# A change to a kernel

A Trainium2 kernel in raw Bass. Each change is traced through the code before it is run; then its result is given, and at the end why.

## The inputs

From the reference program:

~~~python
D_MODEL = 1024
BATCH = 1
SEQ = 256
DEPTH = 1
HG_HEADS = 4
HG_DK = 128
HG_DV = 128
HG_KEY_WIDTH = HG_HEADS * HG_DK
HG_WIDTH = HG_HEADS * HG_DV
HG_CHUNK = 64
MB_HEADS = 8
MB_DH = 64
MB_WIDTH = MB_HEADS * MB_DH
MB_BLOCK = 256
MB_TOPK = 3
MB_QCHUNK = 16
REL_BUCKETS = 32
REL_MAX_DIST = 128
N_GROUPS = 4
EXPERTS_PER_GROUP = 8
N_EXPERTS = N_GROUPS * EXPERTS_PER_GROUP
TOP_K = 2
EXPERT_HIDDEN = 512
MOE_BLOCK = 128
DN_ALPHA = (2.0 * DEPTH) ** 0.25
DN_BETA = (8.0 * DEPTH) ** -0.25
NORM_EPS = 1e-5
IN_SIZES = (HG_KEY_WIDTH, HG_KEY_WIDTH, HG_WIDTH, HG_WIDTH, MB_WIDTH, MB_WIDTH, MB_WIDTH, D_MODEL, D_MODEL)
IN_COLS = sum(IN_SIZES)
DEPTH_2 = 2
FOX_HEADS = 8
FOX_HEAD_DIM = 64
DIFF_HEADS = 4
DIFF_HEAD_DIM = 64
DIFF_V_DIM = 2 * DIFF_HEAD_DIM
FOX_WIDTH = FOX_HEADS * FOX_HEAD_DIM
DIFF_WIDTH = DIFF_HEADS * DIFF_V_DIM
MIX_WIDTH = FOX_WIDTH + DIFF_WIDTH
D_FF = 2816
Q_BLOCK = 128
ROPE_THETA = 10000.0
FFN_RES_WEIGHT = 0.5
IN_COLS_2 = int(sum(IN_SPLITS))
def setup_inputs(seed=0):
    out = dict(first_inputs(seed))
    for name, value in second_inputs(seed + 1).items():
        if name != "x":
            out[name + "_2"] = value
    return out
def setup_inputs(seed=0):
    import zlib
    import numpy as np
    out = dict(_drawn_inputs(seed))
    spreads = {}
    factors = {'lb_logits': 3.875,
     'hg_norm_g': 2.798,
     'rel_bias': 3.114,
     'b_group': 4.058,
     'b_expert': 4.35,
     'ffn1_norm_2': 4.287,
     'lambda_q1_2': 4.528,
     'diff_subln_2': 17.005,
     'ffn2_norm_2': 5.815,
     'final_norm_2': 7.493,
     'mix_norm_2': 2.973,
     'lambda_q2_2': 3.714,
     'lambda_k2_2': 3.305}
    for name, (base, spread) in spreads.items():
        noise = np.random.default_rng([zlib.crc32(name.encode()), seed]).standard_normal(out[name].shape)
        drawn = base * np.exp(spread * noise) if base else spread * noise
        out[name] = __import__('jax').numpy.asarray(drawn.astype(out[name].dtype))
    for name, factor in factors.items():
        out[name] = (out[name] * factor).astype(out[name].dtype)
    return out
~~~

## The kernel

This version passes the check below. Parts that the changes do not touch are left out, as marked.

~~~python
import math
from contextlib import ExitStack
import numpy as np
import concourse.bass as bass
from concourse import mybir
F32 = mybir.dt.float32
F32R = mybir.dt.float32r
I32 = mybir.dt.int32
ALU = mybir.AluOpType
ACT = mybir.ActivationFunctionType
AX = mybir.AxisListType
P = 128
T = 256
TT = T // P
D = 1024
KB = D // P
# ... lines 17 to 20 left out
DH = 64
BUCKETS = 32
MAX_DIST = 128
GROUPS = 4
PER_GROUP = 8
EXPERTS = GROUPS * PER_GROUP
ROUTED = GROUPS + EXPERTS
# ... lines 28 to 33 left out
NEG = -1e30
PER_SLOT = 24
SLOT = PER_SLOT * P
RING = 8
# ... lines 38 to 44 left out
FIRST_SLOTS = 16 + 6
EXPERT_SLOTS = 4
MOE_SLOTS = EXPERTS * EXPERT_SLOTS
WIN = 32
# ... lines 49 to 61 left out
ROUTER_AT = 8 * P
# ... lines 63 to 65 left out
SEEN = (slice(0, P), slice(P, 3 * P))
CONSTS = {"ident": P, "ones": P, "tri": P, "tri_strict": P, "band": SUB * SUB,
# ... lines 68 to 70 left out
PARAMS = {"b_in": T_BLOCKS, "lb": 8, "hg_g": 4, "ln1_g": 8, "ln1_b": 8, "ln2_g": 8, "ln2_b": 8,
          "rel": 8, "final": 8, "layers": LAYERS * 29}
LAYER_PARAMS = {"ffn1": 8, "mix": 8, "ffn2": 8, "subln": 1, "lam": 4}
ROWS = {"b_router": ROUTED}
# ... lines 75 to 80 left out
PAIRS = KB // 2
# ... lines 82 to 90 left out
    n = i // 3
    return n if n < V_FIRST else n + V_SLOTS
def quarter_at(n):
    return 4 + n // 4, n % 4
BAND_AT = [quarter_at(n) for n in (4, 5, 9, 10, 13, 15, 16, 18, 19, 24, 25, 28, 31, 32, 35, 36)]
AB_AT, OUT_AT = 16, 64
MOE_RING = (0, 1, 6, 7, 5, 3, 4, 2)
EXPERT_SETS = 3
ROUNDS = EXPERTS // EXPERT_SETS
LAST_EXPERTS = EXPERTS % EXPERT_SETS
FIRST_FULL = [len(range(i, FIRST_SLOTS, FIRST_RAW)) if i < FIRST_RAW else 0 for i in range(len(PLACES))]
LAYER_FULL = [n + (ROUNDS if i < EXPERT_SLOTS else 0) for i, n in enumerate(FIRST_FULL)]
FIRST_SPLIT = FIRST_SLOTS - 1
FIRST_H = KB + PAIRS + 2 + KB
class Chain:
    def __init__(self, eng, sem):
# ... lines 107 to 111 left out
    def mark(self, instruction):
        instruction.then_inc(self.sem, 1)
        self.n += 1
# ... lines 115 to 121 left out
def program(nc, x_in, first_w, moe_w, layer_w, consts_in, late_in, iota_in, params_in, rows_in, b_v_in, out):
    ctx = ExitStack()
    with ctx:
        def sb(name, shape, dt=F32):
            return ctx.enter_context(nc.sbuf_tensor(name, shape, dt))
        def overlaid(name, shape, before, parts, after):
# ... lines 128 to 136 left out
        def S(name):
            if name not in sems:
                sems[name] = ctx.enter_context(nc.semaphore(name))
            return sems[name]
        c_at, c_n = offsets(CONSTS)
        late_at, late_n = offsets(LATE)
        p_at, p_n = offsets(PARAMS)
# ... lines 144 to 146 left out
        params = sb("params", [P, p_n])
# ... lines 148 to 150 left out
        x_t = sb("x_t", [P, KB, T])
        h_t = sb("h_t", [P, KB, T])
# ... lines 153 to 156 left out
        probs_t = sb("probs_t", [P, 2, TT, T])
# ... lines 158 to 193 left out
        band_p = h_t[:, :, :].rearrange("p (r h) t -> p r h t", r=2)
        attended = sq[:, 4:8, :]
        band_rows = stat[:, 0, :]
        hg_scores = h_t[:, 0:6, :].rearrange("p n t -> p (n t)").rearrange("p (h n t) -> p h n t", h=4, n=3)
        wide = h_t[:, :, :].rearrange("p n (d t) -> p n d t", d=SUB)
        bias_row = probs_t[0:8, 0, :, :].rearrange("p a t -> p (a t)")
        AREA_SLOTS = EXPERT_SLOTS * SLOT
        iota, picked = area[:, AREA_SLOTS:AREA_SLOTS + WINDOWS * P], area[:, AREA_SLOTS + WINDOWS * P:AREA_SLOTS + 10 * P]\
            .rearrange("p (s n) -> p s n", s=2)
        after_sums = sq[:, :, :].rearrange("p k t -> p (k t)")
        share, picked_t, y = (after_sums[:, i * T:(i + 1) * T].rearrange("p (s n) -> p s n", s=2) for i in range(3))
# ... lines 205 to 210 stand in the diff
                       "late": (late_n,)}, AREA - SPLIT)
        qk, od, ncum = three["qk"], three["od"], three["ncum"]
        partner = h_t
        gated, hidden = three["ffn"][:, 0:2, :], three["ffn"][:, 2:4, :]
        pair_t = (probs_t[:, :, :, :].rearrange("p u j t -> p u (j t)"),
# ... lines 216 to 218 left out
        ps = [ctx.enter_context(nc.psum_tensor(f"bank{i}", [P, 512], F32)) for i in range(8)]
        ring_full = [S(f"ring_full{i}") for i in range(RING)]
# ... lines 221 to 231 left out
        def first_raw(n):
            return ring[:, PLACES[n % FIRST_RAW], :]
# ... lines 234 to 238 left out
        def first_slot_used(eng, n):
            if n < AB_AT:
                eng.wait_ge(S("slot_used"), n + 1)
            elif n < AB_AT + 2:
                eng.wait_ge(S("ab_done"), 3 * (n - AB_AT + 1))
            elif n % 2 == AB_AT % 2:
                eng.wait_ge(S("slot_used"), AB_AT + (n - AB_AT) // 2)
            else:
                eng.wait_ge(S("wide_done"), n - AB_AT - 1)
# ... lines 248 to 298 left out
            return lo_first[:, place, :] if place < 2 else lo_last[:, place - 5, :]
        def hi_of(q):
            return w_hi[:, q % HI_BUFS, :]
        part_a, part_b = slice(0, PART_A * P), slice(PART_A * P, SLOT)
        EXPERT_SLOT_USED = ("expert_slot0_used", "expert_slot1_used", "expert_slot2_used", "down_done")
        def settled(eng):
            eng.sem_inc(S("waits_passed"), 1)
        layer_full = [S(f"layer_full{i}") for i in range(len(PLACES))]
        moe_full = ring_full + layer_full[:EXPERT_SLOTS]
        def moe_slot(m):
            return ring[:, MOE_RING[m], :] if m < RING else area[:, (m - RING) * SLOT:(m - RING + 1) * SLOT]
        def moe_fills(m):
            return 16 * FIRST_FULL[m - RING] if m >= RING else 0
        diff_stat = ffs[:, 3, 0, :]
        first_bias = negb_tile[:, 4:12]
        ones, ident = const("ones"), const("ident")
        seen = probs[:, :, :, :].rearrange("p u j t -> p u (j t)")[:, :, 0:3 * P]
        seen_t = probs_t[:, :, :, :].rearrange("p u j t -> p u (j t)")[:, :, 0:3 * P]
        block = ctx.enter_context(nc.Block())
        @block.sync
        def _(sp):
            def fill(m, src):
                sp.dma_start(moe_slot(m), src).then_inc(moe_full[m], 16)
            def slot_of(w, at):
                return w[bass.ds(at, 1)].rearrange("a p n -> (a p) n")
            sp.dma_start(x_t[:], x_in).then_inc(S("x_loaded"), 16)
            for n in range(FIRST_SLOTS):
                if n == 1:
                    sp.dma_start(params[:], params_in).then_inc(S("params_loaded"), 16)
                    sp.dma_start(rows[:], rows_in).then_inc(S("tables_loaded"), 16)
                    sp.dma_start(b_v, b_v_in).then_inc(S("tables_loaded"), 16)
                    sp.dma_start(consts[:], consts_in).then_inc(S("tables_loaded"), 16)
# ... lines 331 to 341 stand in the diff
            def refill(done, held, source):
                before = sp.value_load(meta[0:1, bass.ds(EXPERTS + done + 1, 1)], min_val=1,
                                       max_val=EXPERTS + ASSIGNED // WIN)
                for i in range(EXPERT_SLOTS):
                    sp.wait_ge(S(EXPERT_SLOT_USED[i]), before)
                    fill(EXPERT_SLOTS * held + i, source(i))
            with sp.Fori(0, ROUNDS - 1) as turn:
                for held in range(EXPERT_SETS):
                    done = EXPERT_SETS * turn + held
                    refill(done, held, lambda i: slot_of(moe_w, EXPERT_SLOTS * (done + EXPERT_SETS) + i))
            for held in range(LAST_EXPERTS):
                done = EXPERTS - LAST_EXPERTS - EXPERT_SETS + held
                refill(done, held, lambda i: moe_w[EXPERT_SLOTS * (done + EXPERT_SETS) + i])
            before = sp.value_load(meta[0:1, 2 * EXPERTS - 1:2 * EXPERTS], min_val=1,
                                   max_val=EXPERTS + ASSIGNED // WIN)
            sp.wait_ge(S("down_done"), before)
            settled(sp)
            for q in range(LAYERS * LAYER_SLOTS):
                at = q % len(PLACES)
                if q == len(PLACES) - 1:
                    sp.wait_ge(S("moe_done"), 1)
                elif q >= len(PLACES):
                    slot_consumed(sp, q - len(PLACES))
                sp.dma_start(ring[:, PLACES[at], :], layer_w[q]).then_inc(layer_full[at], 16)
                layer, n = divmod(q - len(PLACES), LAYER_SLOTS)
                for i in PARTNERS_AFTER.get(n - MIX_AT, ()):
                    pair = slice(2 * i, 2 * i + 2)
                    sp.wait_ge(S("qk_read"), PAIRED * layer + i + 1)
                    for b in range(P // 32):
                        to, of = slice(32 * b, 32 * b + 32), slice(32 * (b ^ 1), 32 * (b ^ 1) + 32)
                        sp.dma_start(partner[to, pair, :], qk[of, pair, :]).then_inc(partner_landed[i % 2], 16)
            for p in range(PAIRS):
                pair = slice(2 * p, 2 * p + 2)
                sp.wait_ge(S("h_made"), 2 * p + 2)
                sp.dma_start(out[:, pair, :], h_t[:, pair, :]).then_inc(S("stored"), 16)
            sp.wait_ge(S("stored"), 16 * PAIRS)
        @block.gpsimd
        def _(pool):
            own = Chain(pool, S("pool_own"))
            pool.memset(h_t[:], 0.0).then_inc(S("band_p_zero"), 1)
# ... lines 382 to 399 left out
            def normalised(layer, n):
                pool.wait_ge(S("pair_recip_ready"), 8 * layer + n + 1)
                first = 2 * (n % 2)
                for unit in (first, first + 1):
# ... lines 404 to 406 left out
                    if n < 4 and unit == first:
                        own.mark(m)
# ... lines 409 to 418 left out
            def front_folded(n):
                pool.wait_ge(S("x_updates"), PAIRS * (n - 1) + 2)
                pool.tensor_tensor(h_t[:, 0:2, :], x_t[:, 0:2, :], x_t[:, 2:4, :], ALU.add)\
                    .then_inc(S("x_by_pool"), 1)
            def scaled(layer, f):
                for c in range(CHUNKS):
                    n = CHUNKS * (2 * layer + f) + c
                    pool.wait_ge(S("silu_done"), n + 1)
# ... lines 427 to 440 stand in the diff
                own.mark(pool.tensor_tensor(x_t[:, pair, :], h_t[:, pair, :], by, ALU.mult))
            own.wait()
            for k in range(KB):
                m = pool.tensor_scalar(x_t[:, k, :], x_t[:, k, :], param("ln1_b", k), None, ALU.add)
            m.then_inc(S("x_by_pool"), 1)
            front_folded(2)
            pool.wait_ge(S("x_updates"), 2 * PAIRS)
            pool.dma_start(three["late"], late_in).then_inc(S("late_loaded"), 16)
            for layer in range(LAYERS):
                squares_folded(3 * layer + 1)
                scaled(layer, 0)
# ... lines 452 to 455 left out
                scaled(layer, 1)
        @block.tensor
        def _(pe):
            def half(bank, i, parts=P):
                return ps[bank][0:parts, i * T:(i + 1) * T]
# ... lines 461 to 466 left out
            def folded_sums(n):
                keep_clock(7)
                pe.wait_ge(S("folded"), 2 * n - 1)
                for b in range(2):
                    last = pe.matmul(half(0, 0), ones, h_t[:, b, :], start=b == 0, stop=b == 1)
                last.then_inc(S("sum_ready"), 1)
                keep_clock(11)
                pe.wait_ge(S("folded"), 2 * n)
                for j in range(TT):
                    for b in range(2):
                        last = pe.matmul(ps[1][:, j:j + 1], sq[:, b, j * P:(j + 1) * P], ones[:, 0:1],
                                         start=b == 0, stop=b == 1)
                last.then_inc(S("sum_ready"), 1)
                spread_factor(1, n)
            def keep_clock(n, bank=3):
                for _ in range(n):
                    pe.matmul(half(bank, 0), ident, consts[:, 0:T], start=True, stop=True)
# ... lines 484 to 487 left out
            def score(n):
# ... lines 489 to 492 left out
                for j in range(TT):
                    for unit in range(2):
                        rows_of = slice(DH * unit, DH * (unit + 1))
                        last = pe.matmul(ps[2 + unit][:, SEEN[j]], mq[rows_of, n, j * P:(j + 1) * P],
                                         mk[rows_of, n, 0:(j + 1) * P], start=True, stop=True)
                last.then_inc(S("score_done"), 1)
            def turn(n):
# ... lines 500 to 502 left out
                for unit in range(2):
                    for i in range(3):
                        last = pe.transpose(ps[6 + unit][:, i * P:(i + 1) * P],
                                            seen[:, 2 * (n % 2) + unit, i * P:(i + 1) * P], ident)
                last.then_inc(S("turned"), 1)
            def values(n):
# ... lines 509 to 514 left out
                for i in range(TT):
                    for unit in range(2):
                        at = 512 + (2 * n + unit) * DH
                        last = pe.matmul(ps[5][DH * unit:DH * (unit + 1), i * P:T], vtok[:, i, at:at + DH],
                                         seen_t[:, unit, i * T:(i + 1) * T - i * P], start=i == 0, stop=i == TT - 1,
                                         skip_group_check=True)
                last.then_inc(S("o_ready"), 1)
            pe.wait_ge(S("x_loaded"), 16)
            def diagonal(d):
                pe.wait_ge(S("band_p_ready"), d + 1)
                for h in range(HG_HEADS):
                    last = pe.matmul(ps[4][WIN * h:WIN * (h + 1), 0:T], const("one_row")[:, WIN - 1 - d:2 * WIN - 1 - d],
                                     band_p[:, d % 2, h, :], start=d == 0, stop=d == SUB - 1)
                last.then_inc(S("band_done"), 1)
            def turn_band():
                pe.wait_ge(S("band_rows_ready"), 1)
                for j in range(TT):
                    last = pe.transpose(ps[4][:, j * P:(j + 1) * P], band_rows[:, j * P:(j + 1) * P], ident)
                last.then_inc(S("band_turned"), 1)
            def level(m):
# ... lines 535 to 540 left out
                for h in range(HG_HEADS):
                    if m == 3:
                        last = pe.matmul(ps[7][:, h * P:(h + 1) * P], k_hg[:, h, 0:P], q_hg[:, h, P:T],
                                         start=True, stop=True)
                    for j in range(TT if m < 3 else 0):
                        late_t = q_hg[:, h, j * P:(j + 1) * P].rearrange("p (c two l) -> p c two l", two=2, l=n)[:, :, 1, :]
                        at = (2 * h + j) * (P // 2)
                        last = pe.matmul(ps[(2, 3, 6)[m]][:, at:at + P // 2].rearrange("p (c l) -> p c l", l=n),
                                         k_hg[:, h, j * P:(j + 1) * P], late_t, start=True, stop=True)
                last.then_inc(S("level_done"), 1)
            def hg_out():
# ... lines 552 to 554 left out
                for h in range(HG_HEADS):
# ... lines 556 to 558 left out
                    last = pe.matmul(ps[bank][:, h % 2 * T + P:(h % 2 + 1) * T], vtok[:, 1, h * P:(h + 1) * P],
                                     hg_scores[:, h, 2, :], start=False, stop=True, skip_group_check=True)
                last.then_inc(S("hg_o_ready"), 1)
            def hg_sums():
                pe.wait_ge(S("hg_sq_ready"), 1)
                for n in range(HG_HEADS * TT):
                    last = pe.matmul(ps[3][:, n:n + 1], sq[:, n // 2, n % 2 * P:(n % 2 + 1) * P], ones[:, 0:1],
                                     start=True, stop=True)
                last.then_inc(S("hg_sum_ready"), 1)
            def hg_factors():
                pe.wait_ge(S("factor_ready"), 1)
                for n in range(HG_HEADS * TT):
                    last = pe.matmul(ps[6 + n // 4][:, n % 4 * P:(n % 4 + 1) * P],
                                     diff_stat[:, n:n + 1].to_broadcast([P, P]), ident, start=True, stop=True)
                last.then_inc(S("factor_spread"), 1)
# ... lines 574 to 613 left out
            def column_block(u, side, i, out_ap):
                n, at = slot_of_block(i), i % 3 * KB
                if n == 0:
                    pe.wait_ge(layer_full[0], 16)
# ... lines 618 to 679 left out
            for j in range(3, KB):
                if j % 3 == 0:
                    pe.wait_ge(S("lo_a_ready"), AB_AT + j // 3)
                if j >= 4:
                    pe.wait_ge(S("mixed_ready"), j - 3)
                ab_side(j, 0)
                ab_side(j, 1).then_inc(S("ab_done"), 1)
            def out_block(j, k):
                i = OUT_AT + j * KB
                n, at = AB_AT + i // PER_SLOT, (i % PER_SLOT + k) * P
                return product(half(4 + j // 2, j % 2), first_hi(n)[:, at:at + P], first_lo(n)[:, at:at + P],
                               wide_hi(k), wide_lo(k), k == 0 and j % 2 == 0, k == KB - 1, skip_group_check=True)
# ... lines 692 to 700 left out
            for j in range(2, KB):
# ... lines 702 to 704 left out
                    pe.wait_ge(S("lo_a_ready"), AB_AT + 5)
                for k in range(KB):
                    last = out_block(j, k)
                if j % 2:
                    last.then_inc(S("wide_done"), 1)
# ... lines 710 to 719 stand in the diff
                return first_raw(FIRST_SLOTS - 1)[:, at:at + ROUTED]
            for k in range(KB):
                pe.matmul(ps[3][:, 400:400 + ROUTED], param("ln1_b", k).to_broadcast([P, P]), router(k),
# ... lines 723 to 729 stand in the diff
                for j in range(TT):
# ... lines 731 to 752 stand in the diff
            pe.matmul(ps[3][:, 0:EXPERTS], strict, assigned[:, 0, :], start=True, stop=True)
            pe.matmul(ps[3][:, EXPERTS:2 * EXPERTS], ones, assigned[:, 0, :], start=True, stop=False)
            pe.matmul(ps[3][:, EXPERTS:2 * EXPERTS], strict, assigned[:, 1, :], start=False, stop=True)
            pe.matmul(ps[3][0:EXPERTS, P:2 * P], assigned[:, 0, :], ones, start=True, stop=False)
            pe.matmul(ps[3][0:EXPERTS, P:2 * P], assigned[:, 1, :], ones, start=False, stop=True)\
                .then_inc(S("counts_done"), 1)
            keep_clock(1, 0)
# ... lines 760 to 766 left out
            def combine(start, told=None):
                for side in range(2):
                    for g in range(GROUP):
                        rows_of = slice(WIN * g, WIN * (g + 1))
                        m = pe.matmul(half(4 + g, side), y[rows_of, side, :], share_t[rows_of, :],
                                      start=start and side == 0, stop=True, skip_group_check=True)
                        if told and side:
                            m.then_inc(S(told), 1)
            def expert_weights(n0, at, turn):
                m = n0 + at // SLOT
                if at % SLOT < D:
                    pe.wait_ge(moe_full[m], moe_fills(m) + 16 + 16 * turn)
                    settled(pe)
# ... lines 780 to 782 left out
            combine(True)
            pe.wait_ge(S("meta_ready"), 1)
            def expert(turn, held):
                packed = pe.value_load(meta[0:1, bass.ds(EXPERT_SETS * turn + held, 1)], min_val=1,
                                       max_val=16 * (EXPERTS + ASSIGNED // WIN) + WINDOWS)
                before, passes = packed // 16, packed % 16
                n0 = EXPERT_SLOTS * held
                with pe.Fori(0, passes) as w:
                    pe.wait_ge(S("select_ready"), before + w + 1)
                    settled(pe)
                    for j in range(TT):
                        for g in range(GROUP):
# ... lines 795 to 809 stand in the diff
                    pe.wait_ge(S("picked_t_ready"), before + w + 1)
                    settled(pe)
                    for k in range(KB):
                        weights = expert_weights(n0, k * D, turn)
                        tokens = picked_t[:, k % 2, k // 2 * WIN:(k // 2 + 1) * WIN]
# ... lines 815 to 822 left out
                    pe.wait_ge(S("hid_ready"), before + w + 1)
                    settled(pe)
                    pe.transpose(ps[1][:, 0:P], two["hid"], ident).then_inc(S("hid_turned"), 1)
                    pe.wait_ge(S("hid_t_ready"), before + w + 1)
                    settled(pe)
# ... lines 828 to 845 left out
            def norm_sum(value):
                pe.wait_ge(S("sq_summed"), value)
                pe.matmul(half(4, 0), ones, sq[:, 0, :], start=True, stop=True).then_inc(S("sum_ready"), 1)
# ... lines 849 to 853 left out
            def swiglu(layer, f):
# ... lines 855 to 871 left out
                def down(c):
# ... lines 873 to 875 left out
                    for j in range(KB):
                        m = weight_product(half(4 + j // 2, j % 2), q, (2 * KB + j) * P, hid_hi[:, n % 3, :],
                                           hid_lo[:, n % 3, :], start=c == 0 and j % 2 == 0, stop=c == CHUNKS - 1,
                                           skip_group_check=True)
# ... lines 880 to 890 left out
            def mixer(layer):
# ... lines 892 to 982 left out
                def values(n):
# ... lines 984 to 987 left out
                    for i in range(TT):
                        of = slice(i * T, (i + 1) * T - i * P)
                        if n < 4:
                            m = pe.matmul(ps[6][:, i * P:T], vtok[:, i, 512 + n * P:512 + (n + 1) * P],
                                          pair_t[n % 2][:, 0, of], start=i == 0, stop=i == TT - 1,
                                          skip_group_check=True)
                        else:
                            for unit in range(2):
                                cols = (2 * (n - 4) + unit) * DH
                                m = pe.matmul(ps[6][DH * unit:DH * (unit + 1), i * P:T], vtok[:, i, cols:cols + DH],
                                              pair_t[n % 2][:, unit, of], start=i == 0, stop=i == TT - 1,
                                              skip_group_check=True)
# ... lines 1000 to 1016 left out
                def out_part(k):
# ... lines 1018 to 1022 left out
                    for j in range(KB):
# ... lines 1024 to 1027 left out
                        m = weight_product(half(MIXED_BANKS[j // 2], j % 2), q, (side * KB + j) * P,
                                           h_hi[:, k, :], h_lo[:, k, :], start=k == 0 and j % 2 == 0, stop=k == KB - 1,
                                           skip_group_check=True)
# ... lines 1031 to 1084 left out
            for p in range(PAIRS):
                pe.wait_ge(S("sq_ready"), PAIRS * (2 + 3 * LAYERS) + p + 1)
                for k in (2 * p, 2 * p + 1):
                    for j in range(TT):
                        last = pe.matmul(ps[4][:, j:j + 1], sq[:, k, j * P:(j + 1) * P], ones[:, 0:1],
                                         start=k == j == 0, stop=k == KB - 1, skip_group_check=True)
            last.then_inc(S("sum_ready"), 1)
            spread_factor(4, 3)
        @block.scalar
        def _(act):
# ... lines 1095 to 1098 left out
            def squares(waited, value):
                for p in range(PAIRS):
# ... lines 1101 to 1103 left out
                    act.activation(sq[:, pair, :], x_t[:, pair, :], ACT.Square).then_inc(S("sq_ready"), 1)
            def layer_norm_tail(n, b, told, on=None):
                root("var_ready", n + 1, r_tok[:], r_tok[:], "std_ready")
                for k in range(KB):
                    act.wait_ge(S("scaled"), 4 + k + 1)
# ... lines 1109 to 1128 left out
            def split_hi(n):
                act.wait_ge(layer_full[n % FIRST_RAW], 16 * (n // FIRST_RAW + 1))
# ... lines 1131 to 1133 left out
                act.copy(first_hi(n)[:, cols], first_raw(n)[:, cols]).then_inc(S("hi_a_ready"), 1)
            act.wait_ge(S("x_loaded"), 16)
            for k in range(KB):
                act.copy(wide_hi(k), x_t[:, k, :]).then_inc(S("h_hi_ready"), 1)
# ... lines 1138 to 1197 left out
            def hg_hi(i):
                act.wait_ge(S("hg_normed"), i + 1)
                pair = slice(2 * i, 2 * i + 2)
                act.copy(hi_front[:, pair, :], h_t[:, pair, :]).then_inc(S("h_hi_ready"), 1)
            def mixed_wide_hi(j):
                act.wait_ge(S("mixed_ready"), j + 1)
# ... lines 1204 to 1273 left out
            for k in range(4):
                act.activation(h_t[:, k, :], x_t[:, k, :], ACT.Copy, scale=param("ln1_g", k)).then_inc(S("router_in"), 1)
# ... lines 1276 to 1283 left out
            act.copy(stat[:, 1, :], ps[1][:, T:2 * T]).then_inc(S("router_in"), 1)
# ... lines 1285 to 1290 left out
            act.wait_ge(S("meta_ready"), 1)
            act.activation(lbs[:, 1:2], lbs[:, 4:5], ACT.Silu)
            act.sem_inc(S("y_ready"), 1)
            act.sem_inc(S("share_t_ready"), 1)
            with act.Fori(0, EXPERTS) as e:
                packed = act.value_load(meta[0:1, bass.ds(e, 1)], min_val=1,
                                        max_val=16 * (EXPERTS + ASSIGNED // WIN) + WINDOWS)
                before, passes = packed // 16, packed % 16
                with act.Fori(0, passes) as w:
                    act.wait_ge(S("picked_done"), before + w + 1)
                    settled(act)
                    act.copy(picked, ps[2][:, 0:T].rearrange("p (s n) -> p s n", s=2)).then_inc(S("picked_ready"), 1)
                    act.wait_ge(S("share_turned"), before + w + 1)
                    settled(act)
                    act.copy(share_t, ps[2][:, T:2 * T]).then_inc(S("share_t_ready"), 1)
                    act.wait_ge(S("up_done"), before + w + 1)
                    settled(act)
                    act.activation(two["sg"], ps[0][:, 0:P], ACT.Silu).then_inc(S("moe_silu"), 1)
                    act.wait_ge(S("down_done"), before + w + 1)
                    settled(act)
                    act.copy(y, ps[3][:, 0:T].rearrange("p (s n) -> p s n", s=2)).then_inc(S("y_ready"), 1)
            act.copy(lbs[:, 0:1], lbs[:, 4:5]).then_inc(S("moe_done"), 1)
            def hi_a(q):
                if q >= LAYERS * LAYER_SLOTS:
                    return
                act.wait_ge(layer_full[q % len(PLACES)], 16 * (LAYER_FULL[q % len(PLACES)] + q // len(PLACES) + 1))
# ... lines 1317 to 1323 left out
            def square(p):
                pair = slice(2 * p, 2 * p + 2)
                act.activation(sq[:, pair, :], x_t[:, pair, :], ACT.Square).then_inc(S("sq_ready"), 1)
            def tokens_hi(value, q_before):
                for p in range(PAIRS):
                    act.wait_ge(S("x_updates"), PAIRS * (1 + value) + p + 1)
# ... lines 1330 to 1342 left out
            def swiglu(layer, f):
# ... lines 1344 to 1347 left out
                else:
                    for p in range(PAIRS):
                        act.wait_ge(S("x_updates"), PAIRS * (1 + value) + p + 1)
# ... lines 1351 to 1364 left out
            def mixer(layer):
# ... lines 1366 to 1395 left out
                def mixed_hi(lo, hi):
                    act.copy(h_hi[:, lo:hi, :], h_t[:, lo:hi, :]).then_inc(S("mix_hi_ready"), 1)
# ... lines 1398 to 1469 left out
            for p in range(PAIRS):
                act.wait_ge(S("x_updates"), PAIRS * (2 + 3 * LAYERS) + p + 1)
# ... lines 1472 to 1474 left out
        def _(dve):
            own = Chain(dve, S("dve_own"))
            tt, ts, stt = dve.tensor_tensor, dve.tensor_scalar, dve.scalar_tensor_tensor
            def over(a, n, where=1):
                v = a.unsqueeze(where)
                return v.to_broadcast([*v.shape[:where], n, *v.shape[where + 1:]])
# ... lines 1481 to 1509 left out
            def update(value, p, x_by, by, banks=(4, 5, 6, 7)):
# ... lines 1511 to 1516 left out
                m.then_inc(S("x_updates"), 1)
# ... lines 1518 to 1531 left out
            def rms_factor(value):
                dve.wait_ge(S("sum_ready"), 4 + value)
                ts(stat[:, 1, :], ps[4][:, 0:T], 1.0 / D, EPS, ALU.mult, ALU.add).then_inc(S("var_ready"), 1)
# ... lines 1535 to 1540 left out
            def tokens_lo(value, k):
                dve.wait_ge(S("h_hi_ready"), FIRST_H + KB * (value - 1) + k + 1)
                if value == 1:
                    dve.wait_ge(S("x_updates"), 2 * PAIRS + k // 2 + 1)
# ... lines 1545 to 1556 left out
            def factor_of_tokens(bank, sums, n):
                dve.wait_ge(S("sum_ready"), sums)
                ts(r_tok[:], ps[bank][:, 0:TT], 1.0 / D, EPS, ALU.mult, ALU.add).then_inc(S("var_ready"), 1)
# ... lines 1560 to 1562 left out
            def layer_norm(n, g):
                dve.wait_ge(S("x_updates"), PAIRS * n)
                own(tt(h_t[:, 2:4, :], x_t[:, 4:6, :], x_t[:, 6:8, :], ALU.add))
                dve.wait_ge(S("x_by_pool"), 3)
                tt(h_t[:, 0:2, :], h_t[:, 0:2, :], h_t[:, 2:4, :], ALU.add).then_inc(S("folded"), 1)
# ... lines 1568 to 1571 left out
                for p in range(PAIRS):
                    pair = x_t[:, 2 * p:2 * p + 2, :]
                    tt(pair, pair, over(stat[:, 0, :], 2), ALU.subtract).then_inc(S("centred"), 1)
# ... lines 1575 to 1582 left out
                for k in range(KB):
                    stt(x_t[:, k, :], x_t[:, k, :], param(g, k), ps[1][:, T:2 * T], ALU.mult, ALU.mult)\
                        .then_inc(S("scaled"), 1)
# ... lines 1586 to 1591 left out
            for k in range(KB):
                dve.wait_ge(S("h_hi_ready"), k + 1)
                tt(wide_lo(k), x_t[:, k, :], wide_hi(k).bitcast(F32), ALU.subtract).then_inc(S("h_ready"), 1)
# ... lines 1595 to 1607 left out
            ts(lbs[:, 20:24], param("b_in", 12, 4), DH ** -0.5, None, ALU.mult).then_inc(S("lb_ready"), 1)
# ... lines 1609 to 1675 left out
            def hg_variance():
                dve.wait_ge(S("hg_sum_ready"), 1)
                ts(diff_stat, ps[3][:, 0:8], 1.0 / P, EPS, ALU.mult, ALU.add).then_inc(S("var_ready"), 1)
# ... lines 1679 to 1681 left out
            def hg_norm(i):
# ... lines 1683 to 1686 left out
                tt(h_t[:, pair, :], grow[:, pair, :], halves(6 + i), ALU.mult).then_inc(S("hg_normed"), 1)
# ... lines 1688 to 1692 left out
            def mix(j):
# ... lines 1694 to 1696 left out
                tt(sq[:, j, :], sq[:, j, :], stat[:, j % 2, :], ALU.add).then_inc(S("mixed_ready"), 1)
# ... lines 1698 to 1771 left out
            mixed_wide_lo(4)
            mix(6)
            mixed_wide_lo(5)
            split_lo(20)
            mix(7)
# ... lines 1777 to 1782 stand in the diff
                pair = x_t[:, 2 * p:2 * p + 2, :]
                stt(pair, over(ps[0][:, 0:T], 2), -1.0 / D, pair, ALU.mult, ALU.add).then_inc(S("centred"), 1)
            for i in range(2):
                dve.wait_ge(S("sq_ready"), 2 * i + 2)
                a, b = sq[:, 4 * i:4 * i + 2, :], sq[:, 4 * i + 2:4 * i + 4, :]
                tt(a, a, b, ALU.add).then_inc(S("folded"), 1)
            router_bias = routing[:, 964:964 + ROUTED]
            dve.wait_ge(S("logits_done"), 1)
            own.mark(dve.tensor_copy(router_bias, ps[3][:, 400:400 + ROUTED]))
            for k in range(4, KB):
                ts(h_t[:, k, :], x_t[:, k, :], param("ln1_g", k), None, ALU.mult).then_inc(S("scaled"), 1)
            dve.wait_ge(S("sum_ready"), 2)
            ts(r_tok[:], ps[1][:, 0:TT], 1.0 / D, EPS, ALU.mult, ALU.add).then_inc(S("var_ready"), 1)
# ... lines 1796 to 1799 left out
            logits, e1, e2 = table(64, ROUTED), table(192, EXPERTS), table(256, EXPERTS)
            masked, keyed, rank_of = table(320, EXPERTS), table(384, EXPERTS), table(448, EXPERTS)
            shares = table(832, EXPERTS)
            chosen, keyed_g, shifted = table(512, GROUPS), table(544, GROUPS), table(896, GROUPS)
            penalty = table(576, GROUPS)
# ... lines 1805 to 1808 left out
            def first_of(values, best, rev, key, where):
                own(tt(key, values, over(best, values.shape[2], 2), ALU.is_equal))
                own(tt(key, key, over(rev, TT), ALU.mult))
                own(dve.tensor_reduce(rank, key, AX.X, ALU.max))
                own(tt(where, key, over(rank, values.shape[2], 2), ALU.is_equal))
            dve.wait_ge(S("logits_done"), 2)
            dve.wait_ge(S("factor_ready"), 2)
            for j in range(TT):
                own.mark(stt(logits[:, j, :], ps[2][:, j * ROUTED:(j + 1) * ROUTED], r_tok[:, j:j + 1], router_bias,
                             ALU.mult, ALU.add))
            own.wait()
            lg = logits[:, :, 0:GROUPS]
# ... lines 1821 to 1831 stand in the diff
            own(dve.tensor_reduce(top2, masked, AX.X, ALU.max))
            tt(second, top2, top1, ALU.subtract).then_inc(S("second_shifted"), 1)
            first_of(masked, top2, const("rev_expert"), keyed, e2)
            tt(assigned, e1, e2, ALU.add).then_inc(S("assigned_ready"), 1)
            dve.wait_ge(S("group_exp"), 1)
# ... lines 1837 to 1839 left out
            own(ts(den, second, 1.0, None, ALU.add))
# ... lines 1841 to 1847 left out
            own(ts(more, const("full", EXPERTS), cnt[:, 0:1], None, ALU.is_lt))
            own(dve.tensor_reduce(cnt[:, 1:2], more, AX.X, ALU.add))
            ts(passes, const("ones", EXPERTS), cnt[:, 1:2], None, ALU.add).then_inc(S("counts_ready"), 1)
            own(stt(rank_of, ps[3][:, 0:TT * EXPERTS].rearrange("p (j n) -> p j n", j=TT), 1.0, assigned,
                    ALU.add, ALU.mult))
            own(tt(shares, e1, over(w1, EXPERTS, 2), ALU.mult))
            own(tt(keyed, e2, over(w2, EXPERTS, 2), ALU.mult))
# ... lines 1855 to 1862 left out
            dve.tensor_copy(meta[0:1, 0:EXPERTS], packed_f).then_inc(S("meta_ready"), 1)
            dve.wait_ge(S("iota_loaded"), 16)
            dve.wait_ge(S("meta_ready"), 1)
            with dve.Fori(0, EXPERTS) as e:
                packed = dve.value_load(meta[0:1, bass.ds(e, 1)], min_val=1,
                                        max_val=16 * (EXPERTS + ASSIGNED // WIN) + WINDOWS)
                before, passes_r = packed // 16, packed % 16
                with dve.Fori(0, passes_r) as w:
# ... lines 1871 to 1879 left out
                    dve.wait_ge(S("picked_turned"), before + w + 1)
# ... lines 1881 to 1885 left out
                    dve.wait_ge(S("moe_silu"), before + w + 1)
                    settled(dve)
                    tt(two["hid"], two["sg"], ps[0][:, P:2 * P], ALU.mult).then_inc(S("hid_ready"), 1)
                    dve.wait_ge(S("hid_turned"), before + w + 1)
                    settled(dve)
                    dve.tensor_copy(two["hid_t"], ps[1][:, 0:P]).then_inc(S("hid_t_ready"), 1)
            dve.wait_ge(S("x_by_pool"), 2)
            residual(2, ALPHA, 1.0)
            layer_norm(2, "ln2_g")
            def layer_constants(layer):
                at = late_at["forget"][0] + KB * 8 * layer
                gains = params[:, p_at["layers"][0] + l_n * layer + l_at["mix"][0]:][:, 0:KB]
                tt(forget_w[:], three["late"][:, at:at + KB * 8].rearrange("p (k h) -> p k h", k=KB),
                   over(gains, 8, 2), ALU.mult).then_inc(S("forget_w_ready"), 1)
# ... lines 1900 to 1925 left out
            def mixer(layer):
# ... lines 1927 to 1969 left out
                def diff_variance():
                    dve.wait_ge(S("od_sum_ready"), layer + 1)
                    ts(diff_stat, ps[7][:, 0:8], 1.0 / P, EPS, ALU.mult, ALU.add).then_inc(S("od_var_ready"), 1)
# ... lines 1973 to 1987 left out
                ts(stat[:, 2, :], stat[:, 3, :], DH ** -0.5, None, ALU.mult).then_inc(S("r_ready"), 1)
# ... lines 1989 to 2084 left out
def constant_tables():
# ... lines 2086 to 2088 left out
    half = BUCKETS // 2
# ... lines 2090 to 2136 left out
def layouts(i):
# ... lines 2138 to 2148 left out
    router = np.concatenate([i["w_group"][0], i["w_expert"][0]], axis=1).reshape(KB, P, ROUTED).transpose(1, 0, 2)
# ... lines 2150 to 2152 left out
    moe_w = np.empty((MOE_SLOTS, P, SLOT), np.float32)
# ... lines 2154 to 2186 left out
    params = np.concatenate([
# ... lines 2188 to 2211 left out
~~~

## The check

Each version is built for the chip and then run in the instruction-level simulator with its race detector on. The run must end, and the outputs must be finite and agree with the reference within bounds. A version can fail by a data race, a semaphore race, a deadlock, NaN or inf, wrong values, a read of memory that it has not written, or a refusal by the build. The simulator fills memory that was never written with NaN and refuses most reads of bytes that still belong to an earlier tile.

## Change 1, to the kernel above

~~~diff
--- before.py
+++ after.py
@@ -205,6 +205,8 @@
         share_t = after_sums[:, 3 * T:4 * T]
         two = {n: after_sums[:, 4 * T + i * P:4 * T + (i + 1) * P] for i, n in enumerate(("sg", "hid", "hid_t"))}
         pick = after_sums[:, 6 * T:6 * T + TT * WIN].rearrange("p (j n) -> p j n", j=TT)
+        router_g = probs_t[:, :, :, :].rearrange("p u j t -> p (u j t)")[:, 0:KB * ROUTED]\
+            .rearrange("p (k n) -> p k n", k=KB)
         routing = probs[:, 0:2, :, :].rearrange("p r a t -> p (r a t)")
         counts_t = probs[0:EXPERTS, 2, :, :].rearrange("p a t -> p (a t)")
         three = carve({"qk": (16, T), "od": (4, T), "ncum": (T,), "ffn": (4, T),
@@ -331,11 +333,16 @@
                 if n >= FIRST_RAW:
                     first_slot_used(sp, n - FIRST_RAW)
                 sp.dma_start(first_raw(n), first_w[n]).then_inc(layer_full[n % FIRST_RAW], 16)
-            for m, n in ((0, 18), (1, 19), (5, 19), (2, 20), (6, 20), (4, 21), (7, 21)):
+            for m, n in ((0, 18), (1, 19), (5, 19)):
                 first_slot_used(sp, n)
                 fill(m, moe_w[m])
-            for m in range(RING, RING + EXPERT_SLOTS):
+            sp.wait_ge(S("mixed_ready"), KB)
+            for m in (RING, RING + 1, RING + 3):
                 fill(m, moe_w[m])
+            for m, n in ((2, 20), (6, 20), (4, 21), (7, 21)):
+                first_slot_used(sp, n)
+                fill(m, moe_w[m])
+            fill(RING + 2, moe_w[RING + 2])
             sp.wait_ge(S("logits_done"), 2)
             fill(3, moe_w[3])
             sp.wait_ge(S("meta_ready"), 1)
@@ -427,14 +434,18 @@
                     sg = gated[:, n % 2, :]
                     pool.tensor_tensor(sg, sg, stat[:, 3, :], ALU.mult).then_inc(S("silu_scaled"), 1)
             attention()
-            front_folded(1)
+            pool.wait_ge(S("x_updates"), 2)
+            own(pool.tensor_tensor(h_t[:, 0:2, :], x_t[:, 0:2, :], x_t[:, 2:4, :], ALU.add))
+            pool.wait_ge(S("x_updates"), 3)
+            own(pool.tensor_tensor(h_t[:, 0:2, :], h_t[:, 0:2, :], x_t[:, 4:6, :], ALU.add))
+            pool.tensor_tensor(h_t[:, 0, :], h_t[:, 0, :], h_t[:, 1, :], ALU.add).then_inc(S("x_by_pool"), 1)
             pool.wait_ge(S("wide_done"), PAIRS)
             pool.dma_start(iota, iota_in).then_inc(S("iota_loaded"), 16)
             pool.wait_ge(S("sum_ready"), 2)
             pool.memset(y, 0.0)
             pool.memset(share_t, 0.0).then_inc(S("combine_zero"), 1)
             pool.wait_ge(S("router_in"), 5)
-            pool.wait_ge(S("scaled"), 4)
+            pool.wait_ge(S("meta_ready"), 1)
             for p in range(PAIRS):
                 pair = slice(2 * p, 2 * p + 2)
                 by = stat[:, 1:2, :].to_broadcast([P, 2, T])
@@ -710,10 +721,10 @@
                 elif j == 6:
                     last.then_inc(S("slot_used"), 1)
             pe.wait_ge(S("x_by_pool"), 1)
-            for i, block in enumerate([h_t[:, 0, :], h_t[:, 1, :]] + [x_t[:, k, :] for k in range(4, KB)]):
-                if i in (2, 4):
-                    pe.wait_ge(S("x_updates"), PAIRS - 2 + i // 2)
-                last = pe.matmul(half(0, 0), ones, block, start=i == 0, stop=i == 5)
+            for i, block in enumerate((h_t[:, 0, :], x_t[:, KB - 2, :], x_t[:, KB - 1, :])):
+                if i == 1:
+                    pe.wait_ge(S("x_updates"), PAIRS)
+                last = pe.matmul(half(0, 0), ones, block, start=i == 0, stop=i == 2)
             last.then_inc(S("sum_ready"), 1)
             def router(k):
                 at = ROUTER_AT + k * ROUTED
@@ -723,7 +734,15 @@
                           start=k == 0, stop=False)
             pe.matmul(ps[3][:, 400:400 + ROUTED], ones[0:1, :], row("b_router", 0, ROUTED), start=False, stop=True)\
                 .then_inc(S("logits_done"), 1)
-            keep_clock(3, 7)
+            def logits_of(p):
+                pe.wait_ge(S("centred"), p + 1)
+                for k in (2 * p, 2 * p + 1):
+                    for j in range(TT):
+                        m = pe.matmul(ps[2][:, j * ROUTED:(j + 1) * ROUTED], x_t[:, k, j * P:(j + 1) * P],
+                                      router_g[:, k, :], start=k == j == 0, stop=k == KB - 1, skip_group_check=True)
+                return m
+            for p in range(PAIRS - 1):
+                logits_of(p)
             for i, k in enumerate((0, 1, 4, 5)):
                 if i % 2 == 0:
                     pe.wait_ge(S("folded"), i // 2 + 1)
@@ -731,22 +750,16 @@
                     last = pe.matmul(ps[1][:, j:j + 1], sq[:, k, j * P:(j + 1) * P], ones[:, 0:1],
                                      start=i == j == 0, stop=k == 5, skip_group_check=True)
             last.then_inc(S("sum_ready"), 1)
-            for k in range(KB):
-                if k < 4:
-                    pe.wait_ge(S("router_in"), k + 1)
-                else:
-                    pe.wait_ge(S("scaled"), k - 3)
-                for j in range(TT):
-                    last = pe.matmul(ps[2][:, j * ROUTED:(j + 1) * ROUTED], h_t[:, k, j * P:(j + 1) * P], router(k),
-                                     start=k == j == 0, stop=k == KB - 1, skip_group_check=True)
-            last.then_inc(S("logits_done"), 1)
+            logits_of(PAIRS - 1).then_inc(S("logits_done"), 1)
+            pe.wait_ge(S("router_in"), 4)
+            pe.wait_ge(S("scaled"), 4)
             spread_factor(1, 1)
             for j in range(TT):
                 for k in range(KB):
                     last = pe.transpose(ps[4 + 2 * j + k // 4][:, k % 4 * P:(k % 4 + 1) * P],
                                         h_t[:, k, j * P:(j + 1) * P], ident)
             last.then_inc(S("x_tok_done"), 1)
-            keep_clock(5, 0)
+            keep_clock(2, 0)
             pe.wait_ge(S("assigned_ready"), 1)
             assigned = routing[:, 0:TT * EXPERTS].rearrange("p (j e) -> p j e", j=TT)
             strict = const("tri_strict")
@@ -795,15 +808,15 @@
                             m = pe.matmul(ps[2][WIN * g:WIN * (g + 1), 0:T], pick[:, j, :],
                                           x_tok[:, j, T * g:T * (g + 1)], start=j == 0, stop=j == TT - 1)
                     m.then_inc(S("picked_done"), 1)
-                    pe.wait_ge(S("y_ready"), before + w + 1)
-                    pe.wait_ge(S("share_t_ready"), before + w + 1)
-                    settled(pe)
-                    combine(False)
                     pe.wait_ge(S("picked_ready"), before + w + 1)
                     settled(pe)
                     for side in range(2):
                         m = pe.transpose(ps[1][:, P * (1 + side):P * (2 + side)], picked[:, side, :], ident)
                     m.then_inc(S("picked_turned"), 1)
+                    pe.wait_ge(S("y_ready"), before + w + 1)
+                    pe.wait_ge(S("share_t_ready"), before + w + 1)
+                    settled(pe)
+                    combine(False)
                     for j in range(TT):
                         m = pe.transpose(ps[2][:, T + j * P:T + (j + 1) * P], share[:, j, :], ident)
                     m.then_inc(S("share_turned"), 1)
@@ -1777,6 +1790,9 @@
             mixed_wide_lo(6)
             mixed_wide_lo(7)
             split_lo(21)
+            raw_router = first_raw(FIRST_SLOTS - 1)[:, ROUTER_AT:ROUTER_AT + KB * ROUTED]
+            own.mark(tt(router_g, raw_router.rearrange("p (k n) -> p k n", k=KB),
+                        over(params[:, p_at["ln1_g"][0]:p_at["ln1_g"][0] + KB], ROUTED, 2), ALU.mult))
             residual(1, ALPHA, 1.0)
             dve.wait_ge(S("sum_ready"), 1)
             for p in range(PAIRS):
@@ -1821,11 +1837,10 @@
             own(dve.tensor_reduce(gmax, lg, AX.X, ALU.max))
             tt(shifted, lg, over(gmax, GROUPS, 2), ALU.subtract).then_inc(S("group_shifted"), 1)
             first_of(lg, gmax, const("rev_group"), keyed_g, chosen)
-            own(ts(penalty, chosen, -1.0, -NEG, ALU.add, ALU.mult))
+            own(ts(penalty, chosen, -2.0 * NEG, NEG, ALU.mult, ALU.add))
             le = logits[:, :, GROUPS:].rearrange("p j (g e) -> p j g e", g=GROUPS)
             me = masked.rearrange("p j (g e) -> p j g e", g=GROUPS)
-            own(tt(me, le, over(chosen, PER_GROUP, 3), ALU.mult))
-            own(tt(me, me, over(penalty, PER_GROUP, 3), ALU.add))
+            own(tt(me, le, over(penalty, PER_GROUP, 3), ALU.min))
             own(dve.tensor_reduce(top1, masked, AX.X, ALU.max))
             first_of(masked, top1, const("rev_expert"), keyed, e1)
             own(stt(masked, e1, 3.0 * NEG, masked, ALU.mult, ALU.add))
~~~

### Trace

**1. Hunks, in order.**
- Aliases: `router_g` = `probs_t` floats 0:288 (8*36), viewed [P,8,36].
- SP: the area fills m=8,9,11 move before the fills on slots 20 and 21, behind `mixed_ready` >= 8. m=10 goes last.
- Pool fold: three adds now put x_t blocks 0..5 into `h_t[:, 0, :]`. The later write of x_t waits `meta_ready` instead of `scaled`.
- PE sum: three blocks instead of six.
- PE logits: `logits_of(p)` multiplies centred x_t by `router_g` into ps[2]. `keep_clock(3, 7)` goes, and the waits on `router_in` and `scaled` move.
- `keep_clock(5, 0)` becomes `keep_clock(2, 0)`.
- Expert loop: picked transposes come before `combine(False)`.
- DVE: writes `router_g` after `split_lo(21)`. The group mask becomes a min.

**2. Is the column sum still complete?** Pool waits `x_updates` 2 and adds blocks (0,1)+(2,3) into h_t[0:2]. After 3 it adds (4,5), then h0+h1 goes into h0 and increments `x_by_pool`. Both dependent steps use `own(...)`, so each add has completed before the next reads it. PE reads h_t[0], then at i == 1 waits `x_updates` >= 4 and reads x_t[6] and x_t[7]. Flags are start at i=0 and stop at i=2. All eight blocks are counted once. DVE centres x_t in place only after `sum_ready` 1, which follows `x_by_pool` 1, so Pool's reads are over.

**3. Is `router_g` written before it is read, and from loaded bytes?** Its source is `first_raw(21)` at columns ROUTER_AT = 1024 to 1312. Out blocks of slot 21 are i = 120..127, at positions 0..7, so the router lies after them. DVE has just run `split_lo(21)`. Its body is left out, but it needs the hi part, which ACT's `split_hi(21)` makes after `wait_ge(layer_full[...])`. The params tensor, which also holds `ln1_g`, is already in use by then. PE waits `centred` >= p+1, which a later DVE instruction increments. The VectorE queue is strict FIFO in the Trainium skill's account, with a flush between operations, so that increment follows the `router_g` write. Operands are [P,8,36] against an [P,8] broadcast to 36, all in SBUF on 128 partitions: legal.

**4. What did those `probs_t` bytes hold?** `seen_t` was read by `values(n)` on PE, which increments `o_ready`. The mixed output needs those results, and DVE has finished `mix(7)` before writing. The later user `pair_t` belongs to the layers. `routing` lies in `probs`, a different tensor. No overlap is visible.

**5. Can raw slot 21 be overwritten while `router_g` is being made?** The fills for slot 21 go to `MOE_RING` places 5 and 2 after `wide_done` 4, as before. Place 7 is filled only after `logits_done` 2. The old code read `router(k)` up to that same increment, so place 7 holds it. The second `logits_done` needs `centred` 4, which is after the DVE read. Closed.

**6. Logits arithmetic and PSUM.** p=0: k=0, j=0 has start, which clears the bank's bits. j=1 finds its bits clear and overwrites. A middle trip, p=2 (k=4,5), adds. p=3, k=7 stops and the last matmul increments `logits_done` to 2. Sums in ps[1] run between p=2 and p=3, but in another bank, so their start clears nothing in ps[2]. Columns are 0:36 and 36:72. Value: sum of x_c * (g * W), the same as (x_c * g) * W. `r_tok` and the bias are applied by DVE as before. Earlier readers of ps[2] end with the mixing, hence precede `centred`.

**7. Does anything change x_t during the logits?** DVE scales into h_t only. ACT reads x_t. Pool's `x_t = h_t * by` now waits `meta_ready` 1, which DVE raises after `logits_done` 2, so the PE reads are over. It also covers `scaled` 4, from the same DVE queue. Can Pool's delay deadlock? `combine_zero` is raised before it, and `x_by_pool` 2 is awaited by DVE only after the expert loop. `stat[:, 1, :]` and h_t are not rewritten in printed code until after that wait.

**8. Transposes of h_t.** PE waits `router_in` 4 and `scaled` 4 before them, covering blocks 0..3 and 4..7. Bank 0 for `keep_clock(2, 0)` was last read by the centring, complete by then.

**9. Mask.** `penalty` = chosen * 2e30 - 1e30: +1e30 or about -1e30. The min keeps a chosen group's logits exactly and makes the others -1e30. Then e1 * -3e30 is added for the second choice. All stay inside fp32, and the shapes [P,2,4,8] agree.

**10. Expert loop.** Window w: PE waits `picked_ready` (ACT needs only `picked_done`), transposes into ps[1][:, 128:384], then waits `y_ready` and combines into banks 4..7. The previous reader of bank 1, DVE's hid_t copy, was awaited through `hid_t_ready`. DVE may now read ps[1] during the combine, which touches other banks. `share_turned` still follows the combine, so ACT cannot overwrite share_t early. y is rewritten only after `down_done`. picked_t is rewritten after the previous up products, earlier on PE. In the first trip `y_ready` is 1 by `sem_inc`, so no cycle.

**11. SP order and memory.** (1,19) and (5,19) wait `wide_done` >= 2. PE reaches that after j=3, whose `out_block` reads wide blocks for all k, so `mixed_ready` 8 is already implied. Area slots 0, 1 and 3 are then filled while j=4..7 still run. Do wide_hi/wide_lo or hi/lo buffers lie in them? Those placements are left out. Slot 2 alone is held back to `wide_done` 4, and iota likewise.

**12. Semaphores of those fills.** m=8,9,11 increment `layer_full[0]`, `[1]`, `[3]`, also used by first slots. ACT's wait for slot 21 is on `layer_full[21 % FIRST_RAW]`. If that index is 0, 1 or 3 and `split_hi(21)` has not passed by `wide_done` 2, the fill's increments could meet it. FIRST_RAW and ACT's order there are left out. DVE's `split_lo(21)` follows `mixed_wide_lo(7)`, so it gives no proof for ACT. ACT may do `split_hi(21)` before its last wide copies, which would close it. This remains open.

**13. Weighing.** Logits, fold, mask and loop close on printed lines. The riskiest new access is the early area fill together with its shared `layer_full` semaphores. It rests on `wide_done` >= 2 and `mixed_ready` >= 8, and printed lines show no contradiction. The forecast is a pass, with a semaphore race or data race at those fills as the main alternative.

Verdict before the run: it passes the check (chance of passing: 69 in 100).

### Result

The version failed with a semaphore race.

~~~text
SemaphoreRace: SP (I-105) increments semaphore 111:layer_full1 from 96 to 112 and is not ordered after Activation (I-12411)'s wait for it >= 96, which can be met by SP (I-96) (incremented it to 96) and also by this update: on hardware the wait may pass after either.
~~~

## Trying a fix

Step 12 left this open: I-105 likely is `fill(RING + 1, ...)`, raising `layer_full1` from 96 to 112 beside I-12411's slot 21 wait for 96, met by I-96. `mixed_ready` 8 precedes `split_lo(21)`. Placed after `wide_done` 4, the fill follows slot 21's use. Slot 20's split precedes `mix(7)`.

~~~diff
--- before.py
+++ after.py
@@ -338,10 +338,11 @@
                 fill(m, moe_w[m])
             sp.wait_ge(S("mixed_ready"), KB)
-            for m in (RING, RING + 1, RING + 3):
+            for m in (RING, RING + 3):
                 fill(m, moe_w[m])
             for m, n in ((2, 20), (6, 20), (4, 21), (7, 21)):
                 first_slot_used(sp, n)
                 fill(m, moe_w[m])
-            fill(RING + 2, moe_w[RING + 2])
+            for m in (RING + 1, RING + 2):
+                fill(m, moe_w[m])
             sp.wait_ge(S("logits_done"), 2)
             fill(3, moe_w[3])
~~~

Slot 21's product must wait for its split, so `wide_done` 4 orders the moved fill after the ACT wait, as in the passing version. Counts and bytes stay the same. The fills of `RING` and `RING + 3` remain early; they may still meet a buffer whose placement is left out, and a hidden data race there or at `router_g` is the main risk. Chance of passing: 84 in 100.

The patched version passed the check.

The run confirms that ordering area slot 1's fill behind `wide_done` 4 removes the race; the patched version was not run on a chip. The patch cures the fault and gives up only that fill's early start, while `RING` and `RING + 3` stay early. That slot 21's product waits for its split rests partly on left-out lines. No run tested the other hunks alone, so none is proven by itself.

## Why change 1 failed

The rule is the message's: an update that could also meet a wait must be ordered after that wait, or after the increments that the wait counts. Before the change every area fill came after `first_slot_used(sp, 21)`, which gave that order.

A chip could be harmed: SP does not wait for slot 21's load before the early fill, and the Trainium skill's DMA page says that two DMAs in flight on one semaphore can fill each other's count, so ACT could split stale weights. How often it would happen is unknown.

The trace in hindsight. Step 12 reached the place but left it: "FIRST_RAW and ACT's order there are left out... This remains open." Step 13 then turned that into "printed lines show no contradiction" and a pass. What was assumed is that ACT passes its slot 21 wait before these fills are issued.

Printed code gave grounds for doubt. `wide_done` 2 comes with j=3, whose last weights are blocks 88 to 95, in slot 19; slot 21 starts at block 120, with j=7. With `mixed_ready` 8 ahead of `split_lo(21)` as well, neither wait is shown to reach slot 21, while the removed order, `wide_done` 4, did. And 21 modulo any `FIRST_RAW` from 3 to 7 is 0, 1 or 3, exactly the semaphores of the three early fills.

Step 11 checked when the fills start and asked about bytes; its `wide_done` count stands.

To carry over. When a DMA is moved earlier and shares its semaphore with earlier loads, show, for every older wait on that semaphore that its increment could also meet, that the new order puts it after that wait or after the increments that the wait counts, not just that the destination bytes are free.
